# A change to a kernel

A Trainium2 kernel in Tile for eight cores. Each change is traced through the code before it is run; then its result is given, and at the end why.

## The inputs

From the reference program:

~~~python
D_MODEL = 1024
BATCH = 1
SEQ = 1024
DEPTH = 1
CHUNK = 64
Q_BLOCK = 128
PLE_DIM = 256
GLA_HEADS = 4
GLA_DK = D_MODEL // 8
GLA_DV = D_MODEL // 4
GLA_LOWRANK = 16
GLA_TAU = 16.0
SB_HEADS = 8
SB_DH = D_MODEL // 8
GLA_QK = GLA_HEADS * GLA_DK
GLA_V = GLA_HEADS * GLA_DV
SB_W = SB_HEADS * SB_DH
EPS = 1e-6
kernel_name = "hybrid_gla_stickbreak_gated_block"
_drawn_inputs = setup_float32
def setup_float32(seed: int = 0) -> dict:
    key = jax.random.key(0)
    ks = jax.random.split(key, 16)
    d_in = _d_in()
    f32 = jnp.float32
    def nrm(k, shape, fan_in):
        return jax.random.normal(k, shape, f32) * (fan_in ** -0.5)
    def gain(k, shape):
        return 1.0 + 0.05 * jax.random.normal(k, shape, f32)
    return {
        "x": jax.random.normal(ks[0], (BATCH, SEQ, D_MODEL), f32),
        "p": jax.random.normal(ks[1], (DEPTH, BATCH, SEQ, PLE_DIM), f32),
        "g_mix": gain(ks[2], (DEPTH, D_MODEL)),
        "w_in": nrm(ks[3], (DEPTH, D_MODEL, d_in), D_MODEL),
        "w_alpha": nrm(ks[4], (DEPTH, GLA_LOWRANK, GLA_QK), GLA_LOWRANK),
        "b_alpha": 0.5 + 0.1 * jax.random.normal(ks[5], (DEPTH, GLA_QK), f32),
        "g_gla_out": gain(ks[6], (DEPTH, GLA_HEADS, GLA_DV)),
        "w_out_gla": nrm(ks[7], (DEPTH, GLA_V, D_MODEL), GLA_V),
        "w_out_sb": nrm(ks[8], (DEPTH, SB_W, D_MODEL), SB_W),
        "w_out": nrm(ks[9], (DEPTH, D_MODEL, D_MODEL), D_MODEL),
        "g_ple": gain(ks[10], (DEPTH, D_MODEL)),
        "w_ple_gate": nrm(ks[11], (DEPTH, D_MODEL, D_MODEL), D_MODEL),
        "w_ple": nrm(ks[12], (DEPTH, PLE_DIM, D_MODEL), PLE_DIM),
        "g_final": gain(ks[13], (D_MODEL,)),
    }
def setup_float32(seed=0):
    import zlib
    import numpy as np
    out = dict(_drawn_inputs(seed))
    spreads = {}
    factors = {'b_alpha': 4.586, 'g_gla_out': 3.976, 'g_ple': 20.903}
    for name, (base, spread) in spreads.items():
        noise = np.random.default_rng([zlib.crc32(name.encode()), seed]).standard_normal(out[name].shape)
        drawn = base * np.exp(spread * noise) if base else spread * noise
        out[name] = __import__('jax').numpy.asarray(drawn.astype(out[name].dtype))
    for name, factor in factors.items():
        out[name] = (out[name] * factor).astype(out[name].dtype)
    return out
def setup_inputs():
    return {k: jnp.asarray(v).astype(jnp.bfloat16) for k, v in setup_float32(0).items()}
~~~

## The kernel

This version passes the check below. Parts that the changes do not touch are left out, as marked.

~~~python
import numpy as np
import concourse.bass as bass
import concourse.tile as tile
from concourse import libnrt, mybir
from concourse.masks import make_identity
from concourse.kernels.custom_comms.mesh import (
    tile_mesh_allgather_device,
    tile_mesh_alltoall_device,
)
BF = mybir.dt.bfloat16
F16 = mybir.dt.float16
F32 = mybir.dt.float32
ACTF = mybir.ActivationFunctionType
ALU = mybir.AluOpType
GROUPS = [list(range(8))]
EPS = 1e-6
CLAMP = 40.0
OFF_QA, OFF_KA, OFF_VA, OFF_LR, OFF_GA = 0, 512, 1024, 2048, 2064
OFF_QB, OFF_KB, OFF_VB, OFF_GB, OFF_M = 3088, 4112, 5136, 6160, 7184
def input_shard_spec():
    pair = ("core_a", "core_b")
    return {
        "w_alpha": (None, None, pair),
        "b_alpha": (None, pair),
        "g_gla_out": (None, pair, None),
    }
def kernel(tc, ins, outs):
# ... lines 28 to 37 left out
    with ExitStack() as st:
        cp = st.enter_context(tc.sbuf_pool(name="const", bufs=1))
        wp = st.enter_context(tc.sbuf_pool(name="wts", bufs=1))
        big = st.enter_context(tc.sbuf_pool(name="big", bufs=1))
        KB = 1024
        RX, RM, RH, RW, RT = 0, 16 * KB, 48 * KB, 64 * KB, 86 * KB
        RB = 94 * KB
        sp = st.enter_context(tc.sbuf_pool(name="sp", bufs=1))
        sb = st.enter_context(tc.sbuf_pool(name="sb", bufs=3))
        pacc = st.enter_context(tc.psum_pool(name="pacc", bufs=3))
        pz = st.enter_context(tc.psum_pool(name="pz", bufs=4))
        po = st.enter_context(tc.psum_pool(name="po", bufs=1))
        xt = []
        def xload(i):
            t = big.tile([128, 1024], BF, name=f"xt{i}", offset=RX + i * 2 * KB)
            nc.sync.dma_start(out=t[:], in_=x_d[i * 128:(i + 1) * 128, :])
            xt.append(t)
        wnext = [RW]
        def wload(off, n, name):
            t = big.tile([128, 8, n], BF, name=name, offset=wnext[0])
            wnext[0] += 16 * n
            nc.sync.dma_start(out=t[:], in_=w_in[:, :, bass.ds(off, n)])
            return t
        prow = cp.tile([19, 128], BF, name="prow")
        xload(0)
        xload(1)
        nc.gpsimd.dma_start(out=prow[0:8, :], in_=ins["g_mix"][0].rearrange("(k p) -> k p", p=128))
        nc.gpsimd.dma_start(out=prow[8:16, :], in_=ins["g_ple"][0].rearrange("(k p) -> k p", p=128))
        nc.gpsimd.dma_start(out=prow[16:17, :], in_=ins["b_alpha"][:, :])
        nc.gpsimd.dma_start(out=prow[17:19, :], in_=ins["g_gla_out"][0, 0].rearrange("(b p) -> b p", p=128))
# ... lines 68 to 78 left out
        wlr = wp.tile([128, 8, 16], BF, name="wlr")
        nc.sync.dma_start(out=wlr[:], in_=w_in[:, :, OFF_LR:OFF_LR + 16])
        wal = wp.tile([16, 128], BF, name="wal")
        nc.sync.dma_start(out=wal[:], in_=ins["w_alpha"][0])
        wka = wload(OFF_KA + head * 128, 128, "wka")
        wva = wload(OFF_VA + head * 256, 256, "wva")
        wqa = wload(OFF_QA + head * 128, 128, "wqa")
        x_own = sp.tile([128, 1024], BF, name="x_own")
        p_own = sp.tile([128, 256], BF, name="p_own")
        for a in range(2):
            nc.sync.dma_start(out=x_own[a * 64:(a + 1) * 64, :], in_=x_d[bass.ds(pid * 64 + a * 512, 64), :])
            nc.sync.dma_start(out=p_own[a * 64:(a + 1) * 64, :], in_=p_d[bass.ds(pid * 64 + a * 512, 64), :])
        flag_t = nc.inline_tensor(np.tile(np.array([[0.0], [1.0]], np.float32), (4, 128)).reshape(8, 128), name="flagtab")
        flag = cp.tile([128, 1], F32, name="flag")
        nc.sync.dma_start(out=flag[:], in_=flag_t[bass.ds(pid, 1), :].rearrange("o p -> p o"))
        wm = big.tile([128, 8, 2048], BF, name="wm", offset=RM)
        nc.sync.dma_start(out=wm[:], in_=w_in[:, :, OFF_M:OFF_M + 2048])
        def wfull(key, name, k=8, off=None):
            t = wp.tile([128, k, 1024], BF, name=name) if off is None else big.tile([128, k, 1024], BF, name=name, offset=off)
            nc.sync.dma_start(out=t[:], in_=ins[key][0].rearrange("(k p) c -> p k c", p=128))
            return t
        wpl = wfull("w_ple", "wpl", 2)
        wos = wfull("w_out_sb", "wos")
        gfin = cp.tile([128, 1024], BF, name="gfin")
        nc.sync.dma_start(out=gfin[:], in_=ins["g_final"][:].unsqueeze(0).to_broadcast([128, 1024]))
        ident = cp.tile([128, 128], BF, name="ident")
        make_identity(nc, ident[:])
        mhalf = cp.tile([128, 1], F32, name="mhalf")
        nc.gpsimd.memset(mhalf[:], -0.5)
        identf = cp.tile([128, 128], F32, name="identf")
        nc.gpsimd.tensor_copy(out=identf[:], in_=ident[:])
        onesm = cp.tile([128, 128], F32, name="onesm")
        nc.gpsimd.memset(onesm[:], 1.0)
        nc.scalar.preload_act_table_set("sigmoid_and_others")
        ptp = pz.tile([128, 8, 128], BF, name="pt", tag="z")
        nc.tensor.transpose(ptp[:, 0, 0:20][:, 0:19], prow[:], ident[0:19, 0:19])
        pcol = cp.tile([128, 19], F32, name="pcol")
        nc.vector.tensor_copy(out=pcol[:], in_=ptp[:, 0, 0:19])
        gm, gple, bal, gg = pcol[:, 0:8], pcol[:, 8:16], pcol[:, 16:17], pcol[:, 17:19]
        NOSYNC = mybir.DependencyInfo(mybir.DependencyClass.NoSync, mybir.DependencyReason.DATA)
        def after(inst, *prev):
            for q in prev:
                tc.add_manual_dep(inst.ins, q.ins.name, NOSYNC, reason="activation table order")
            return inst
        sig_insts, exp_insts, pre = [], [], []
        def act_el(**kw):
            i = after(nc.scalar.activation(**kw), pre[0])
            exp_insts.append(i)
            return i
        def rms_rs(src, name, n=1024):
            junk = sb.tile([128, 1024], BF, name="junk", bufs=1)
            ss = sb.tile([128, 1], F32, name="ss", bufs=4)
            nc.scalar.activation(out=junk[:], in_=src, func=ACTF.Square, accum_out=ss[:])
            rs = sb.tile([128, 1], F32, name="rs", bufs=4)
            nc.gpsimd.tensor_scalar(out=rs[:], in0=ss[:], scalar1=1.0 / n, scalar2=EPS, op0=ALU.mult, op1=ALU.add)
            nc.gpsimd.tensor_tensor(out=rs[:], in0=rs[:], in1=mhalf[:], op=ALU.pow)
            return rs
        def transpose_to(dst, src, gain):
            pt = pz.tile([128, 8, 128], BF, name="pt", tag="z")
            for k in range(8):
                nc.tensor.transpose(pt[:, k, :], src[:, k * 128:(k + 1) * 128], ident[:])
            if gain is None:
                nc.vector.tensor_copy(out=dst, in_=pt[:])
            else:
                nc.vector.tensor_tensor(out=dst, in0=pt[:], in1=gain.unsqueeze(2).to_broadcast([128, 8, 128]), op=ALU.mult)
        hT = big.tile([128, 8, 1024], BF, name="hT", offset=RH)
        hTo = sp.tile([128, 8, 128], BF, name="hTo")
        def norm_tile(src, dst):
            rs = rms_rs(src[:], "x")
            xn = big.tile([128, 1024], BF, name="xn", offset=RW + 4 * KB)
            nc.vector.tensor_scalar(out=xn[:], in0=src[:], scalar1=rs[:], scalar2=None, op0=ALU.mult)
            transpose_to(dst, xn, gm)
        ssx = cp.tile([128, 8], F32, name="ssx")
        rsn = cp.tile([128, 8], F32, name="rsn")
        rsB = sp.tile([128, 1024], F32, name="rsB")
        def raw_tile(i):
            transpose_to(hT[:, :, i * 128:(i + 1) * 128], xt[i], gm)
            junk = sb.tile([128, 1024], BF, name="junk", bufs=1)
            nc.scalar.activation(out=junk[:], in_=xt[i][:], func=ACTF.Square, accum_out=ssx[:, i:i + 1])
        def rs_half(hf):
            sl = slice(hf * 4, hf * 4 + 4)
            nc.gpsimd.tensor_scalar(out=rsn[:, sl], in0=ssx[:, sl], scalar1=1.0 / 1024, scalar2=EPS, op0=ALU.mult, op1=ALU.add)
            nc.gpsimd.tensor_tensor(out=rsn[:, sl], in0=rsn[:, sl], in1=mhalf[:].to_broadcast([128, 4]), op=ALU.pow)
            dg = sb.tile([128, 4, 128], F32, name="dg", tag="zc", bufs=4)
            nc.gpsimd.tensor_tensor(out=dg[:], in0=identf[:].unsqueeze(1).to_broadcast([128, 4, 128]),
                                    in1=rsn[:, sl].unsqueeze(2).to_broadcast([128, 4, 128]), op=ALU.mult)
            ps = pacc.tile([128, 512], F32, name="acc")
            nc.tensor.matmul(ps[:], lhsT=onesm[:], rhs=dg[:].rearrange("p a b -> p (a b)"), start=True, stop=True)
            nc.vector.tensor_copy(out=rsB[:, hf * 512:(hf + 1) * 512], in_=ps[:])
        def projT(w, col, m, src, lo, n=512):
            ps = pacc.tile([128, 512], F32, name="acc")
            for k in range(8):
                nc.tensor.matmul(ps[:m, :n], lhsT=w[:, k, col:col + m], rhs=src[:, k, lo:lo + n],
                                 start=(k == 0), stop=(k == 7))
            return ps
        xoff = [RX]
        def xtmp(name):
            t = big.tile([128, 512], F32, name=name, offset=xoff[0])
            xoff[0] += 2 * KB
            return t
        def silu_from(ps, rsb, gain, name):
            g = xtmp(name + "_g")
            nc.vector.tensor_tensor(out=g[:], in0=ps, in1=rsb, op=ALU.mult)
            e = xtmp(name + "_e")
            sig_insts.append(nc.scalar.activation(out=e[:], in_=g[:], func=ACTF.Sigmoid))
            r = sp.tile([128, 512], BF, name=name)
            if gain is None:
                nc.gpsimd.tensor_tensor(out=r[:], in0=g[:], in1=e[:], op=ALU.mult)
            else:
                nc.vector.scalar_tensor_tensor(out=r[:], in0=g[:], scalar=gain, in1=e[:], op0=ALU.mult, op1=ALU.mult)
            return r
        scale = 128.0 ** -0.5
        sgb, sga = [], []
        qTb = sp.tile([128, 1024], BF, name="qTb")
        kTb = sp.tile([128, 1024], BF, name="kTb")
        def sb_gate(hf):
            sl = slice(hf * 512, (hf + 1) * 512)
            ps = projT(wgb, 0, 128, hT, hf * 512)
            sgb.append(silu_from(ps[:], rsB[:, sl], None, f"sgb{hf}"))
        def sb_k(hf):
            sl = slice(hf * 512, (hf + 1) * 512)
            ps = projT(wkb, 0, 128, hT, hf * 512)
            nc.vector.tensor_tensor(out=kTb[:, sl], in0=ps[:], in1=rsB[:, sl], op=ALU.mult)
        def sb_q(hf):
            sl = slice(hf * 512, (hf + 1) * 512)
            ps = projT(wqb, 0, 128, hT, hf * 512)
            nc.vector.scalar_tensor_tensor(out=qTb[:, sl], in0=ps[:], scalar=scale, in1=rsB[:, sl], op0=ALU.mult, op1=ALU.mult)
        for i in range(4):
            raw_tile(i)
# ... lines 208 to 215 left out
        ntri = cp.tile([128, 128], F16, name="ntri")
# ... lines 217 to 219 left out
        nones = cp.tile([128, 128], F16, name="nones")
        nc.gpsimd.memset(nones[:], -1.0)
        ones = cp.tile([128, 128], BF, name="ones")
        nc.gpsimd.memset(ones[:], 1.0)
        m01 = cp.tile([128, 128], F16, name="m01")
# ... lines 225 to 227 left out
        mneg = cp.tile([128, 128], BF, name="mneg")
# ... lines 229 to 231 left out
        mpast = cp.tile([128, 4, 128], mybir.dt.int8, name="mpast")
        mfut = cp.tile([128, 4, 128], mybir.dt.int8, name="mfut")
        tm = sb.tile([128, 4, 128], BF, name="tm", tag="q2", bufs=2)
# ... lines 235 to 239 left out
        tm2 = sb.tile([128, 4, 128], BF, name="tm2", tag="q2", bufs=2)
# ... lines 241 to 245 left out
        rmask = cp.tile([128, 8, 64], F32, name="rmask")
        nc.gpsimd.memset(rmask[:], 1.0)
        nc.gpsimd.memset(rmask[:, :, 0:1], 0.0)
        epsb = cp.tile([128, 1], F32, name="epsb")
        nc.gpsimd.memset(epsb[:], EPS)
        oneb = cp.tile([128, 1], F32, name="oneb")
        nc.gpsimd.memset(oneb[:], 1.0)
        hTh = big.tile([128, 8, 512], BF, name="hTh", offset=RT)
        nc.vector.tensor_copy(out=hTh[:], in_=hT[:, :, bass.ds((vpid % 2) * 512, 512)])
        rsBh = sp.tile([128, 512], F32, name="rsBh")
        nc.vector.tensor_copy(out=rsBh[:], in_=rsB[:, bass.ds((vpid % 2) * 512, 512)])
        rsnh = cp.tile([128, 4], F32, name="rsnh")
        nc.vector.tensor_copy(out=rsnh[:], in_=rsn[:, bass.ds((vpid % 2) * 4, 4)])
        for b in range(2):
            ps = projT(wga, b * 128, 128, hTh, 0)
            sga.append(silu_from(ps[:], rsBh[:], gg[:, b:b + 1], f"sga{b}"))
        pre.append(after(nc.scalar.preload_act_table_set("natural_log_exp_and_others"), *sig_insts))
        sb_k(1)
        sb_q(1)
        vb = sp.tile([128, 8, 128], BF, name="vb")
        for b2 in range(2):
            ps = pacc.tile([128, 512], F32, name="acc")
            for bb in range(4):
                b = b2 * 4 + bb
                for k in range(8):
                    nc.tensor.matmul(ps[:, bb * 128:(bb + 1) * 128], lhsT=hT[:, k, b * 128:(b + 1) * 128],
                                     rhs=wvb[:, k, :], start=(k == 0 and bb == 0), stop=(k == 7), skip_group_check=True)
            nc.vector.tensor_tensor(out=vb[:, b2 * 4:b2 * 4 + 4, :], in0=ps[:].rearrange("p (a b) -> p a b", b=128),
                                    in1=rsn[:, b2 * 4:b2 * 4 + 4].unsqueeze(2).to_broadcast([128, 4, 128]), op=ALU.mult)
        sendB = sp.tile([128, 8, 128], BF, name="sendB")
        sendA = sp.tile([128, 8, 128], BF, name="sendA")
        for g in range(2):
            oT = po.tile([128, 512], F32, name="oT")
            lacc = sb.tile([128, 512], F16, name="lacc", tag="lacc", bufs=2)
            nc.gpsimd.memset(lacc[:], 0.0)
            jmax = 4 * g + 3
            for j in range(jmax, -1, -1):
# ... lines 283 to 286 left out
                z = pz.tile([128, 512], F32, name="z", tag="z")
                kj = kTb[:, j * 128:(j + 1) * 128]
                nc.tensor.matmul(z[:, :n], lhsT=kj, rhs=qTb[:, t0:t0 + n], start=True, stop=True, skip_group_check=True)
                zc = sb.tile([128, 512], F32, name="zc", tag="zc", bufs=4)
# ... lines 291 to 293 left out
                L = sb.tile([128, 512], F16, name="L", tag="L", bufs=3)
# ... lines 295 to 301 left out
                w = sb.tile([128, 512], BF, name="w", tag="w", bufs=2)
                act_el(out=w[:, :n], in_=z[:, :n], func=ACTF.Exp)
                if j > 0:
                    nc.gpsimd.tensor_tensor(out=lacc[:, o0:o0 + n], in0=lacc[:, o0:o0 + n], in1=L[:, :n], op=ALU.add)
                nc.tensor.matmul(oT[:, o0:o0 + n], lhsT=vb[:, j, :], rhs=w[:, :n], start=(j == jmax), stop=(j == 0),
                                 skip_group_check=True)
            s = sgb[g]
            nc.vector.tensor_tensor(out=sendB[:, :, g * 64:64 + g * 64], in0=oT[:].rearrange("p (s t) -> p s t", t=64),
                                    in1=s[:].rearrange("p (s t) -> p s t", t=64), op=ALU.mult)
        recvB = big.tile([128, 8, 128], BF, name="recvB", offset=RB)
        tile_mesh_alltoall_device(tc, recvB[:], sendB[:], replica_groups=GROUPS)
        def softplus_neg(u, bias):
            xoff[0] = RX
            ny = xtmp("ny")
            nc.vector.tensor_scalar(out=ny[:], in0=u, scalar1=-1.0, scalar2=bias, op0=ALU.mult, op1=ALU.add)
            zc = xtmp("nzc")
            nc.vector.tensor_scalar(out=zc[:], in0=ny[:], scalar1=CLAMP, scalar2=None, op0=ALU.min)
            act_el(out=zc[:], in_=zc[:], func=ACTF.Exp)
            act_el(out=zc[:], in_=zc[:], func=ACTF.Ln, bias=oneb[:])
            spt = xtmp("spt")
            nc.vector.tensor_tensor(out=spt[:], in0=zc[:], in1=ny[:], op=ALU.max)
            return spt
        nbal = cp.tile([128, 1], F32, name="nbal")
        nc.gpsimd.tensor_scalar(out=nbal[:], in0=bal, scalar1=-1.0, scalar2=None, op0=ALU.mult)
        ps = projT(wlr, 0, 16, hTh, 0)
        lrT = sp.tile([16, 512], BF, name="lrT")
        nc.vector.tensor_tensor(out=lrT[:], in0=ps[:16, :], in1=rsBh[:16, :], op=ALU.mult)
        ups = pacc.tile([128, 512], F32, name="acc")
        nc.tensor.matmul(ups[:], lhsT=wal[:], rhs=lrT[:], start=True, stop=True)
        spt = softplus_neg(ups[:], nbal[:])
        cs = big.tile([128, 8, 64], F32, name="cs", offset=RX + 8 * KB)
# ... lines 333 to 335 left out
        eb = sp.tile([128, 8, 64], F32, name="eb")
        enb = sp.tile([128, 8, 64], F32, name="enb")
# ... lines 338 to 341 left out
        ctot = cp.tile([128, 8], F32, name="ctot")
        nc.vector.tensor_copy(out=ctot[:], in_=cs[:, :, 63])
        cinc = cp.tile([128, 9], F32, name="cinc")
        nc.vector.memset(cinc[:, 0:1], 0.0)
        onesf = cp.tile([128, 8], F32, name="onesf")
# ... lines 347 to 349 left out
        dpre = cp.tile([128, 8], F32, name="dpre")
        act_el(out=dpre[:], in_=cinc[:, 0:8], func=ACTF.Exp, scale=-1.0 / 16)
        ebr = big.tile([128, 512], F32, name="ebr", offset=RX + 10 * KB)
        enbr = big.tile([128, 512], F32, name="enbr", offset=RX + 12 * KB)
# ... lines 354 to 356 left out
        kd = sp.tile([128, 512], BF, name="kd")
        ki = sp.tile([128, 512], BF, name="ki")
        nc.vector.tensor_tensor(out=kd[:], in0=kps[:], in1=enbr[:], op=ALU.mult)
        nc.vector.tensor_tensor(out=ki[:], in0=kps[:], in1=ebr[:], op=ALU.mult)
        ke = sp.tile([128, 8, 64], BF, name="ke")
# ... lines 362 to 364 left out
        keT = sp.tile([128, 2, 4, 128], BF, name="keT")
        nc.gpsimd.memset(keT[:], 0.0)
        ptk = pz.tile([128, 8, 128], BF, name="pt", tag="z")
        for b in range(4):
            nc.tensor.transpose(ptk[:, b, :], ke2[:, b * 128:(b + 1) * 128], ident[:])
        for cc in range(2):
            nc.vector.tensor_copy(out=keT[cc * 64:(cc + 1) * 64, cc], in_=ptk[cc * 64:(cc + 1) * 64, 0:4, :])
        va = sp.tile([128, 4, 256], BF, name="va")
        for b2 in range(2):
            ps = pacc.tile([128, 512], F32, name="acc")
            for bb in range(2):
                b = b2 * 2 + bb
                for k in range(8):
                    nc.tensor.matmul(ps[:, bb * 256:(bb + 1) * 256], lhsT=hTh[:, k, b * 128:(b + 1) * 128],
                                     rhs=wva[:, k, :], start=(k == 0 and bb == 0), stop=(k == 7), skip_group_check=True)
            for bb in range(2):
# ... lines 381 to 383 left out
        Sb = sp.tile([128, 9, 256], BF, name="Sb")
        for c2 in range(4):
            kv = pacc.tile([128, 512], F32, name="acc")
            for cc in range(2):
                nc.tensor.matmul(kv[:, cc * 256:(cc + 1) * 256], lhsT=keT[:, cc, c2, :],
                                 rhs=va[:, c2, :], start=True, stop=True, skip_group_check=True)
            for cc in range(2):
                n = c2 * 2 + cc
                Sn = sb.tile([128, 256], F32, name="Sn", bufs=3)
                if n == 0:
                    nc.vector.tensor_copy(out=Sn[:], in_=kv[:, 0:256])
                else:
                    nc.vector.scalar_tensor_tensor(out=Sn[:], in0=Sf[0][:], scalar=eb[:, n, 63:64],
                                                   in1=kv[:, cc * 256:(cc + 1) * 256], op0=ALU.mult, op1=ALU.add)
                nc.gpsimd.tensor_copy(out=Sb[:, n + 1, :], in_=Sn[:])
                Sf[0] = Sn
        st_all = sp.tile([128, 8, 256], BF, name="st_all")
        st_mine = sp.tile([128, 256], BF, name="st_mine")
        nc.gpsimd.tensor_copy(out=st_mine[:], in_=Sb[:, 8, :])
        tile_mesh_allgather_device(tc, st_all[:], st_mine[:], "R p f -> S p R f", replica_groups=GROUPS)
        qps = projT(wqa, 0, 128, hTh, 0)
        qd = sp.tile([128, 512], BF, name="qd")
        qi = sp.tile([128, 512], BF, name="qi")
        qD = sp.tile([128, 8, 64], BF, name="qD")
        nc.vector.scalar_tensor_tensor(out=qd[:], in0=qps[:], scalar=scale, in1=ebr[:], op0=ALU.mult, op1=ALU.mult)
        nc.vector.scalar_tensor_tensor(out=qi[:], in0=qps[:], scalar=scale, in1=enbr[:], op0=ALU.mult, op1=ALU.mult)
        nc.vector.tensor_tensor(out=qD[:], in0=qd[:].rearrange("p (a b) -> p a b", b=64),
                                in1=dpre[:].unsqueeze(2).to_broadcast([128, 8, 64]), op=ALU.mult)
        attn = sp.tile([128, 4, 128], BF, name="attn")
        nc.gpsimd.memset(attn[:], 0.0)
        for (kk, qq, mm) in ((kd, qd, mpast), (ki, qi, mfut)):
            pp = pacc.tile([128, 512], F32, name="acc")
            for b in range(4):
                nc.tensor.matmul(pp[:, b * 128:(b + 1) * 128], lhsT=kk[:, b * 128:(b + 1) * 128],
                                 rhs=qq[:, b * 128:(b + 1) * 128], start=True, stop=True, skip_group_check=True)
            nc.vector.copy_predicated(out=attn[:].rearrange("p a b -> p (a b)"),
                                      mask=mm[:].rearrange("p a b -> p (a b)"), data=pp[:])
        s8 = sp.tile([128, 256], BF, name="s8")
        nc.vector.tensor_scalar(out=s8[:].unsqueeze(1), in0=st_all[:, bass.ds((vpid // 2) * 2, 1), :], scalar1=flag[:], scalar2=None, op0=ALU.mult)
        ops = []
        sq = []
        for b in range(2):
            o = pacc.tile([128, 512], F32, name="acc")
# ... lines 427 to 429 left out
            for n in range(1, 8):
                nc.tensor.matmul(o[:, n * 64:(n + 1) * 64], lhsT=Sb[:, n, b * 128:(b + 1) * 128],
                                 rhs=qd[:, n * 64:(n + 1) * 64], start=False, stop=False, skip_group_check=True)
            nc.tensor.matmul(o[:], lhsT=s8[:, b * 128:(b + 1) * 128], rhs=qD[:].rearrange("p a b -> p (a b)"),
                             start=False, stop=True, skip_group_check=True)
            q2 = sb.tile([128, 512], BF, name="q2", bufs=2)
            nc.scalar.activation(out=q2[:], in_=o[:], func=ACTF.Square)
            of = sb.tile([128, 512], F32, name="of", tag="t32", bufs=4)
            nc.vector.tensor_tensor(out=of[:], in0=o[:], in1=sga[b][:], op=ALU.mult)
            ops.append(of)
            sq.append(q2)
        ssp = pacc.tile([128, 512], F32, name="acc")
        for b in range(2):
            nc.tensor.matmul(ssp[:], lhsT=ones[:], rhs=sq[b][:], start=(b == 0), stop=(b == 1))
        rsg = sb.tile([128, 512], F32, name="rsg", tag="t32", bufs=4)
        act_el(out=rsg[:], in_=ssp[:], func=ACTF.Ln, scale=1.0 / 256, bias=epsb[:])
        act_el(out=rsg[:], in_=rsg[:], func=ACTF.Exp, scale=-0.5)
        for b in range(2):
            nc.vector.tensor_tensor(out=sendA[:, :, b * 64:(b + 1) * 64], in0=ops[b][:].rearrange("p (s t) -> p s t", t=64),
                                    in1=rsg[:].rearrange("p (s t) -> p s t", t=64), op=ALU.mult)
        recvA = big.tile([128, 8, 128], BF, name="recvA", offset=RB + 2 * KB)
        tile_mesh_alltoall_device(tc, recvA[:], sendA[:], replica_groups=GROUPS)
        norm_tile(x_own, hTo[:])
        sm = big.tile([128, 4, 512], BF, name="sm", offset=RW + 8 * KB)
        for q in (2, 3, 0, 1):
            ps = pacc.tile([128, 512], F32, name="acc")
            for k in range(8):
                nc.tensor.matmul(ps[:], lhsT=hTo[:, k, :], rhs=wm[:, k, q * 512:(q + 1) * 512], start=(k == 0), stop=(k == 7))
            nc.vector.tensor_copy(out=sm[:, q, :], in_=ps[:])
        pT = sp.tile([128, 2, 128], BF, name="pT")
        pt = pz.tile([128, 8, 128], BF, name="pt", tag="z")
        for k in range(2):
            nc.tensor.transpose(pt[:, k, :], p_own[:, k * 128:(k + 1) * 128], ident[:])
        nc.vector.tensor_copy(out=pT[:], in_=pt[:, 0:2, :])
        ple = big.tile([128, 1024], BF, name="ple", offset=RW + 20 * KB)
        for hf in range(2):
            ps = pacc.tile([128, 512], F32, name="acc")
# ... lines 467 to 469 left out
        wo = wfull("w_out", "wo", off=RH)
        wog = wfull("w_out_gla", "wog", off=RX)
        wpg = wfull("w_ple_gate", "wpg", off=RM)
        rA = big.tile([128, 4, 2, 2, 64], BF, name="rA", offset=RT)
# ... lines 474 to 478 left out
        mg = big.tile([128, 1024], BF, name="mg", offset=RW + 12 * KB)
        mgT = big.tile([128, 8, 128], BF, name="mgT", offset=RW + 14 * KB)
        uT = big.tile([128, 8, 128], BF, name="uT", offset=RW + 18 * KB)
        t2s = []
        for hf in range(2):
            sl = slice(hf * 512, (hf + 1) * 512)
            pb = pacc.tile([128, 512], F32, name="acc")
            for k in range(8):
                nc.tensor.matmul(pb[:], lhsT=recvB[:, k, :], rhs=wos[:, k, sl], start=(k == 0), stop=(k == 7))
            t2 = sb.tile([128, 512], F32, name="t2", tag="t32", bufs=4)
            nc.vector.tensor_tensor(out=t2[:], in0=pb[:], in1=sm[:, 2 + hf, :], op=ALU.mult)
            t2s.append(t2)
        for hf in range(2):
            sl = slice(hf * 512, (hf + 1) * 512)
            pa = pacc.tile([128, 512], F32, name="acc")
            for k in range(8):
                h, b = k // 2, k % 2
                nc.tensor.matmul(pa[:], lhsT=rA[:, h, b, :, :].rearrange("p a t -> p (a t)"), rhs=wog[:, k, sl],
                                 start=(k == 0), stop=(k == 7))
            t1 = sb.tile([128, 512], F32, name="t1", tag="t32", bufs=4)
            nc.vector.tensor_tensor(out=t1[:], in0=pa[:], in1=sm[:, hf, :], op=ALU.mult)
            nc.vector.tensor_tensor(out=mg[:, sl], in0=t1[:], in1=t2s[hf][:], op=ALU.add)
        def transpose_half(dst, src, hf, gain):
            pt = pz.tile([128, 8, 128], BF, name="pt", tag="z")
            for k in range(4):
                nc.tensor.transpose(pt[:, k, :], src[:, (hf * 4 + k) * 128:(hf * 4 + k + 1) * 128], ident[:])
            if gain is None:
                nc.vector.tensor_copy(out=dst[:, hf * 4:hf * 4 + 4, :], in_=pt[:, 0:4, :])
            else:
                nc.vector.tensor_tensor(out=dst[:, hf * 4:hf * 4 + 4, :], in0=pt[:, 0:4, :],
                                        in1=gain[:, hf * 4:hf * 4 + 4].unsqueeze(2).to_broadcast([128, 4, 128]), op=ALU.mult)
        def two_half_mm(srcT, src, w, gain):
            ps = [pz.tile([128, 512], F32, name="z", tag="z") for _ in range(2)]
            for kh in range(2):
                transpose_half(srcT, src, kh, gain)
                for hf in range(2):
                    for k in range(kh * 4, kh * 4 + 4):
                        nc.tensor.matmul(ps[hf][:], lhsT=srcT[:, k, :], rhs=w[:, k, hf * 512:(hf + 1) * 512],
                                         start=(k == 0), stop=(k == 7), skip_group_check=True)
            return ps
        x1 = big.tile([128, 1024], F32, name="x1", offset=RW)
        xb = big.tile([128, 1024], BF, name="xb", offset=RW + 16 * KB)
        x2 = big.tile([128, 1024], F32, name="x2", offset=RW + 4 * KB)
        ps = two_half_mm(mgT, mg, wo, None)
        for hf in range(2):
            sl = slice(hf * 512, (hf + 1) * 512)
            nc.vector.tensor_tensor(out=xb[:, sl], in0=ps[hf][:], in1=x_own[:, sl], op=ALU.add)
            nc.vector.tensor_tensor(out=x1[:, sl], in0=ps[hf][:], in1=x_own[:, sl], op=ALU.add)
        rs = rms_rs(x1[:], "x1")
        ps = two_half_mm(uT, xb, wpg, gple)
        s2 = cp.tile([128, 2], F32, name="s2")
        for hf in range(2):
            sl = slice(hf * 512, (hf + 1) * 512)
            e = sb.tile([128, 512], F32, name="sig", tag="t32", bufs=4)
            nc.scalar.activation(out=e[:], in_=ps[hf][:], func=ACTF.Sigmoid, scale=rs[:])
            nc.vector.tensor_tensor(out=e[:], in0=e[:], in1=ple[:, sl], op=ALU.mult)
            nc.vector.tensor_tensor(out=x2[:, sl], in0=e[:], in1=x1[:, sl], op=ALU.add)
            junk = sb.tile([128, 1024], BF, name="junk", bufs=1)
            nc.scalar.activation(out=junk[:, 0:512], in_=x2[:, sl], func=ACTF.Square, accum_out=s2[:, hf:hf + 1])
        ss2 = cp.tile([128, 1], F32, name="ss2")
        nc.vector.tensor_tensor(out=ss2[:], in0=s2[:, 0:1], in1=s2[:, 1:2], op=ALU.add)
        rs2 = cp.tile([128, 1], F32, name="rs2")
        nc.gpsimd.tensor_scalar(out=rs2[:], in0=ss2[:], scalar1=1.0 / 1024, scalar2=EPS, op0=ALU.mult, op1=ALU.add)
        nc.gpsimd.tensor_tensor(out=rs2[:], in0=rs2[:], in1=mhalf[:], op=ALU.pow)
        yo = big.tile([128, 1024], BF, name="yo", offset=RT + 6 * KB)
        for hf in range(2):
            sl = slice(hf * 512, (hf + 1) * 512)
            nc.vector.scalar_tensor_tensor(out=yo[:, sl], in0=x2[:, sl], scalar=rs2[:], in1=gfin[:, sl], op0=ALU.mult, op1=ALU.mult)
        yall = big.tile([128, 8, 1024], BF, name="yall", offset=RM + 16 * KB)
        o4 = out[0].rearrange("(a r j) d -> a j r d", a=2, j=64)
        with tc.collective(replica_groups=GROUPS, shared_outs=[yall[:]], sems=2) as cc:
            for arm in tc.SwitchCoreId([mybir.EngineType.Pool], n=128):
                r = arm.logical % 8
                node0 = arm.logical - r
# ... lines 553 to 573 left out
~~~

## The check

Each version is built for the chip and then run in the instruction-level simulator with its race detector on. The run must end, and the outputs must be finite and agree with the reference within bounds. A version can fail by a data race, a semaphore race, a deadlock, NaN or inf, wrong values, a read of memory that it has not written, or a refusal by the build. The simulator fills memory that was never written with NaN and refuses most reads of bytes that still belong to an earlier tile. Tile gives a tile its slot at its first write; tiles of one tag take their slots in the order in which the code first writes them, while other ready work may be reordered; a deadlock over slots is found when the kernel is built.

## Change 1, to the kernel above

~~~diff
--- before.py
+++ after.py
@@ -58,13 +58,11 @@
             wnext[0] += 16 * n
             nc.sync.dma_start(out=t[:], in_=w_in[:, :, bass.ds(off, n)])
             return t
-        prow = cp.tile([19, 128], BF, name="prow")
+        pm = cp.tile([8, 128], BF, name="pm")
+        prow = cp.tile([11, 128], BF, name="prow")
         xload(0)
+        nc.sync.dma_start(out=pm[:], in_=ins["g_mix"][0].rearrange("(k p) -> k p", p=128))
         xload(1)
-        nc.gpsimd.dma_start(out=prow[0:8, :], in_=ins["g_mix"][0].rearrange("(k p) -> k p", p=128))
-        nc.gpsimd.dma_start(out=prow[8:16, :], in_=ins["g_ple"][0].rearrange("(k p) -> k p", p=128))
-        nc.gpsimd.dma_start(out=prow[16:17, :], in_=ins["b_alpha"][:, :])
-        nc.gpsimd.dma_start(out=prow[17:19, :], in_=ins["g_gla_out"][0, 0].rearrange("(b p) -> b p", p=128))
         xload(2)
         xload(3)
         wgb = wload(OFF_GB + pid * 128, 128, "wgb")
@@ -83,6 +81,9 @@
         wka = wload(OFF_KA + head * 128, 128, "wka")
         wva = wload(OFF_VA + head * 256, 256, "wva")
         wqa = wload(OFF_QA + head * 128, 128, "wqa")
+        nc.sync.dma_start(out=prow[0:8, :], in_=ins["g_ple"][0].rearrange("(k p) -> k p", p=128))
+        nc.sync.dma_start(out=prow[8:9, :], in_=ins["b_alpha"][:, :])
+        nc.sync.dma_start(out=prow[9:11, :], in_=ins["g_gla_out"][0, 0].rearrange("(b p) -> b p", p=128))
         x_own = sp.tile([128, 1024], BF, name="x_own")
         p_own = sp.tile([128, 256], BF, name="p_own")
         for a in range(2):
@@ -110,11 +111,12 @@
         onesm = cp.tile([128, 128], F32, name="onesm")
         nc.gpsimd.memset(onesm[:], 1.0)
         nc.scalar.preload_act_table_set("sigmoid_and_others")
-        ptp = pz.tile([128, 8, 128], BF, name="pt", tag="z")
-        nc.tensor.transpose(ptp[:, 0, 0:20][:, 0:19], prow[:], ident[0:19, 0:19])
-        pcol = cp.tile([128, 19], F32, name="pcol")
-        nc.vector.tensor_copy(out=pcol[:], in_=ptp[:, 0, 0:19])
-        gm, gple, bal, gg = pcol[:, 0:8], pcol[:, 8:16], pcol[:, 16:17], pcol[:, 17:19]
+        def rows_to_cols(rows, n, name):
+            pt = pz.tile([128, 8, 128], BF, name="pt", tag="z")
+            nc.tensor.transpose(pt[:, 0, 0:(n + 1) // 2 * 2][:, 0:n], rows[:], ident[0:n, 0:n])
+            c = cp.tile([128, n], F32, name=name)
+            nc.vector.tensor_copy(out=c[:], in_=pt[:, 0, 0:n])
+            return c
         NOSYNC = mybir.DependencyInfo(mybir.DependencyClass.NoSync, mybir.DependencyReason.DATA)
         def after(inst, *prev):
             for q in prev:
@@ -203,6 +205,7 @@
             sl = slice(hf * 512, (hf + 1) * 512)
             ps = projT(wqb, 0, 128, hT, hf * 512)
             nc.vector.scalar_tensor_tensor(out=qTb[:, sl], in0=ps[:], scalar=scale, in1=rsB[:, sl], op0=ALU.mult, op1=ALU.mult)
+        gm = rows_to_cols(pm, 8, "gm")
         for i in range(4):
             raw_tile(i)
         rs_half(0)
@@ -250,6 +253,8 @@
         nc.gpsimd.memset(epsb[:], EPS)
         oneb = cp.tile([128, 1], F32, name="oneb")
         nc.gpsimd.memset(oneb[:], 1.0)
+        pcol = rows_to_cols(prow, 11, "pcol")
+        gple, bal, gg = pcol[:, 0:8], pcol[:, 8:9], pcol[:, 9:11]
         hTh = big.tile([128, 8, 512], BF, name="hTh", offset=RT)
         nc.vector.tensor_copy(out=hTh[:], in_=hT[:, :, bass.ds((vpid % 2) * 512, 512)])
         rsBh = sp.tile([128, 512], F32, name="rsBh")
@@ -263,7 +268,7 @@
         sb_k(1)
         sb_q(1)
         vb = sp.tile([128, 8, 128], BF, name="vb")
-        for b2 in range(2):
+        def sb_v(b2):
             ps = pacc.tile([128, 512], F32, name="acc")
             for bb in range(4):
                 b = b2 * 4 + bb
@@ -274,7 +279,7 @@
                                     in1=rsn[:, b2 * 4:b2 * 4 + 4].unsqueeze(2).to_broadcast([128, 4, 128]), op=ALU.mult)
         sendB = sp.tile([128, 8, 128], BF, name="sendB")
         sendA = sp.tile([128, 8, 128], BF, name="sendA")
-        for g in range(2):
+        def sb_attend(g):
             oT = po.tile([128, 512], F32, name="oT")
             lacc = sb.tile([128, 512], F16, name="lacc", tag="lacc", bufs=2)
             nc.gpsimd.memset(lacc[:], 0.0)
@@ -308,8 +313,14 @@
             s = sgb[g]
             nc.vector.tensor_tensor(out=sendB[:, :, g * 64:64 + g * 64], in0=oT[:].rearrange("p (s t) -> p s t", t=64),
                                     in1=s[:].rearrange("p (s t) -> p s t", t=64), op=ALU.mult)
-        recvB = big.tile([128, 8, 128], BF, name="recvB", offset=RB)
-        tile_mesh_alltoall_device(tc, recvB[:], sendB[:], replica_groups=GROUPS)
+        sm = big.tile([128, 4, 512], BF, name="sm", offset=RW + 8 * KB)
+        def m_proj(q):
+            ps = pacc.tile([128, 512], F32, name="acc")
+            for k in range(8):
+                nc.tensor.matmul(ps[:], lhsT=hTo[:, k, :], rhs=wm[:, k, q * 512:(q + 1) * 512], start=(k == 0), stop=(k == 7))
+            nc.vector.tensor_copy(out=sm[:, q, :], in_=ps[:])
+        sb_v(0)
+        sb_attend(0)
         def softplus_neg(u, bias):
             xoff[0] = RX
             ny = xtmp("ny")
@@ -324,7 +335,7 @@
         nbal = cp.tile([128, 1], F32, name="nbal")
         nc.gpsimd.tensor_scalar(out=nbal[:], in0=bal, scalar1=-1.0, scalar2=None, op0=ALU.mult)
         ps = projT(wlr, 0, 16, hTh, 0)
-        lrT = sp.tile([16, 512], BF, name="lrT")
+        lrT = big.tile([16, 512], BF, name="lrT", offset=RX + 14 * KB)
         nc.vector.tensor_tensor(out=lrT[:], in0=ps[:16, :], in1=rsBh[:16, :], op=ALU.mult)
         ups = pacc.tile([128, 512], F32, name="acc")
         nc.tensor.matmul(ups[:], lhsT=wal[:], rhs=lrT[:], start=True, stop=True)
@@ -369,6 +380,7 @@
             nc.tensor.transpose(ptk[:, b, :], ke2[:, b * 128:(b + 1) * 128], ident[:])
         for cc in range(2):
             nc.vector.tensor_copy(out=keT[cc * 64:(cc + 1) * 64, cc], in_=ptk[cc * 64:(cc + 1) * 64, 0:4, :])
+        sb_v(1)
         va = sp.tile([128, 4, 256], BF, name="va")
         for b2 in range(2):
             ps = pacc.tile([128, 512], F32, name="acc")
@@ -389,7 +401,7 @@
                                  rhs=va[:, c2, :], start=True, stop=True, skip_group_check=True)
             for cc in range(2):
                 n = c2 * 2 + cc
-                Sn = sb.tile([128, 256], F32, name="Sn", bufs=3)
+                Sn = sb.tile([128, 256], F32, name="Sn", bufs=2)
                 if n == 0:
                     nc.vector.tensor_copy(out=Sn[:], in_=kv[:, 0:256])
                 else:
@@ -401,6 +413,9 @@
         st_mine = sp.tile([128, 256], BF, name="st_mine")
         nc.gpsimd.tensor_copy(out=st_mine[:], in_=Sb[:, 8, :])
         tile_mesh_allgather_device(tc, st_all[:], st_mine[:], "R p f -> S p R f", replica_groups=GROUPS)
+        sb_attend(1)
+        recvB = big.tile([128, 8, 128], BF, name="recvB", offset=RB)
+        tile_mesh_alltoall_device(tc, recvB[:], sendB[:], replica_groups=GROUPS)
         qps = projT(wqa, 0, 128, hTh, 0)
         qd = sp.tile([128, 512], BF, name="qd")
         qi = sp.tile([128, 512], BF, name="qi")
@@ -418,6 +433,9 @@
                                  rhs=qq[:, b * 128:(b + 1) * 128], start=True, stop=True, skip_group_check=True)
             nc.vector.copy_predicated(out=attn[:].rearrange("p a b -> p (a b)"),
                                       mask=mm[:].rearrange("p a b -> p (a b)"), data=pp[:])
+        norm_tile(x_own, hTo[:])
+        m_proj(2)
+        m_proj(3)
         s8 = sp.tile([128, 256], BF, name="s8")
         nc.vector.tensor_scalar(out=s8[:].unsqueeze(1), in0=st_all[:, bass.ds((vpid // 2) * 2, 1), :], scalar1=flag[:], scalar2=None, op0=ALU.mult)
         ops = []
@@ -434,14 +452,14 @@
                              start=False, stop=True, skip_group_check=True)
             q2 = sb.tile([128, 512], BF, name="q2", bufs=2)
             nc.scalar.activation(out=q2[:], in_=o[:], func=ACTF.Square)
-            of = sb.tile([128, 512], F32, name="of", tag="t32", bufs=4)
+            of = sb.tile([128, 512], F32, name="of", tag="t32", bufs=3)
             nc.vector.tensor_tensor(out=of[:], in0=o[:], in1=sga[b][:], op=ALU.mult)
             ops.append(of)
             sq.append(q2)
         ssp = pacc.tile([128, 512], F32, name="acc")
         for b in range(2):
             nc.tensor.matmul(ssp[:], lhsT=ones[:], rhs=sq[b][:], start=(b == 0), stop=(b == 1))
-        rsg = sb.tile([128, 512], F32, name="rsg", tag="t32", bufs=4)
+        rsg = sb.tile([128, 512], F32, name="rsg", tag="t32", bufs=3)
         act_el(out=rsg[:], in_=ssp[:], func=ACTF.Ln, scale=1.0 / 256, bias=epsb[:])
         act_el(out=rsg[:], in_=rsg[:], func=ACTF.Exp, scale=-0.5)
         for b in range(2):
@@ -449,13 +467,8 @@
                                     in1=rsg[:].rearrange("p (s t) -> p s t", t=64), op=ALU.mult)
         recvA = big.tile([128, 8, 128], BF, name="recvA", offset=RB + 2 * KB)
         tile_mesh_alltoall_device(tc, recvA[:], sendA[:], replica_groups=GROUPS)
-        norm_tile(x_own, hTo[:])
-        sm = big.tile([128, 4, 512], BF, name="sm", offset=RW + 8 * KB)
-        for q in (2, 3, 0, 1):
-            ps = pacc.tile([128, 512], F32, name="acc")
-            for k in range(8):
-                nc.tensor.matmul(ps[:], lhsT=hTo[:, k, :], rhs=wm[:, k, q * 512:(q + 1) * 512], start=(k == 0), stop=(k == 7))
-            nc.vector.tensor_copy(out=sm[:, q, :], in_=ps[:])
+        m_proj(0)
+        m_proj(1)
         pT = sp.tile([128, 2, 128], BF, name="pT")
         pt = pz.tile([128, 8, 128], BF, name="pt", tag="z")
         for k in range(2):
@@ -485,65 +498,91 @@
             pb = pacc.tile([128, 512], F32, name="acc")
             for k in range(8):
                 nc.tensor.matmul(pb[:], lhsT=recvB[:, k, :], rhs=wos[:, k, sl], start=(k == 0), stop=(k == 7))
-            t2 = sb.tile([128, 512], F32, name="t2", tag="t32", bufs=4)
+            t2 = big.tile([128, 512], F32, name=f"t2{hf}", offset=RW + (4 + 2 * hf) * KB)
             nc.vector.tensor_tensor(out=t2[:], in0=pb[:], in1=sm[:, 2 + hf, :], op=ALU.mult)
             t2s.append(t2)
+        qs = [slice(q * 256, (q + 1) * 256) for q in range(4)]
+        def banks():
+            return [pz.tile([128, 512], F32, name="z", tag="z") for _ in range(2)]
+        def quarter(ps, q):
+            return ps[q // 2][:, (q % 2) * 256:(q % 2) * 256 + 256]
+        def mm(ps, q, ks, lhs, w, fresh):
+            for k in ks:
+                nc.tensor.matmul(quarter(ps, q), lhsT=lhs(k), rhs=w[:, k, qs[q]],
+                                 start=(fresh and k == 0 and q % 2 == 0), stop=(k == 7), skip_group_check=True)
+        def transpose_q(dst, src, q, gain):
+            pt = pacc.tile([128, 2, 128], BF, name="ptq", tag="acc")
+            for k in range(2):
+                nc.tensor.transpose(pt[:, k, :], src[:, (q * 2 + k) * 128:(q * 2 + k + 1) * 128], ident[:])
+            if gain is None:
+                nc.scalar.copy(out=dst[:, q * 2:q * 2 + 2, :], in_=pt[:])
+            else:
+                nc.vector.tensor_tensor(out=dst[:, q * 2:q * 2 + 2, :], in0=pt[:],
+                                        in1=gain[:, q * 2:q * 2 + 2].unsqueeze(2).to_broadcast([128, 2, 128]), op=ALU.mult)
+        def chained(ps, srcT, src, w, gain, fresh, done):
+            L = lambda k: srcT[:, k, :]
+            for q in range(4):
+                mm(ps, q, (0, 1), L, w, fresh)
+            transpose_q(srcT, src, 2, gain)
+            for q in range(4):
+                mm(ps, q, (2, 3), L, w, fresh)
+            transpose_q(srcT, src, 3, gain)
+            for q in range(2):
+                mm(ps, q, (4, 5), L, w, fresh)
+            for q in range(2):
+                mm(ps, q, (6, 7), L, w, fresh)
+                done(q)
+            for q in range(2, 4):
+                mm(ps, q, (4, 5, 6, 7), L, w, fresh)
+                done(q)
+        x1 = banks()
         for hf in range(2):
-            sl = slice(hf * 512, (hf + 1) * 512)
-            pa = pacc.tile([128, 512], F32, name="acc")
-            for k in range(8):
-                h, b = k // 2, k % 2
-                nc.tensor.matmul(pa[:], lhsT=rA[:, h, b, :, :].rearrange("p a t -> p (a t)"), rhs=wog[:, k, sl],
-                                 start=(k == 0), stop=(k == 7))
-            t1 = sb.tile([128, 512], F32, name="t1", tag="t32", bufs=4)
-            nc.vector.tensor_tensor(out=t1[:], in0=pa[:], in1=sm[:, hf, :], op=ALU.mult)
-            nc.vector.tensor_tensor(out=mg[:, sl], in0=t1[:], in1=t2s[hf][:], op=ALU.add)
-        def transpose_half(dst, src, hf, gain):
-            pt = pz.tile([128, 8, 128], BF, name="pt", tag="z")
-            for k in range(4):
-                nc.tensor.transpose(pt[:, k, :], src[:, (hf * 4 + k) * 128:(hf * 4 + k + 1) * 128], ident[:])
-            if gain is None:
-                nc.vector.tensor_copy(out=dst[:, hf * 4:hf * 4 + 4, :], in_=pt[:, 0:4, :])
-            else:
-                nc.vector.tensor_tensor(out=dst[:, hf * 4:hf * 4 + 4, :], in0=pt[:, 0:4, :],
-                                        in1=gain[:, hf * 4:hf * 4 + 4].unsqueeze(2).to_broadcast([128, 4, 128]), op=ALU.mult)
-        def two_half_mm(srcT, src, w, gain):
-            ps = [pz.tile([128, 512], F32, name="z", tag="z") for _ in range(2)]
-            for kh in range(2):
-                transpose_half(srcT, src, kh, gain)
-                for hf in range(2):
-                    for k in range(kh * 4, kh * 4 + 4):
-                        nc.tensor.matmul(ps[hf][:], lhsT=srcT[:, k, :], rhs=w[:, k, hf * 512:(hf + 1) * 512],
-                                         start=(k == 0), stop=(k == 7), skip_group_check=True)
-            return ps
-        x1 = big.tile([128, 1024], F32, name="x1", offset=RW)
+            nc.tensor.matmul(x1[hf][:], lhsT=ident[:], rhs=x_own[:, hf * 512:(hf + 1) * 512], start=True, stop=False,
+                             skip_group_check=True)
         xb = big.tile([128, 1024], BF, name="xb", offset=RW + 16 * KB)
         x2 = big.tile([128, 1024], F32, name="x2", offset=RW + 4 * KB)
-        ps = two_half_mm(mgT, mg, wo, None)
-        for hf in range(2):
-            sl = slice(hf * 512, (hf + 1) * 512)
-            nc.vector.tensor_tensor(out=xb[:, sl], in0=ps[hf][:], in1=x_own[:, sl], op=ALU.add)
-            nc.vector.tensor_tensor(out=x1[:, sl], in0=ps[hf][:], in1=x_own[:, sl], op=ALU.add)
-        rs = rms_rs(x1[:], "x1")
-        ps = two_half_mm(uT, xb, wpg, gple)
-        s2 = cp.tile([128, 2], F32, name="s2")
-        for hf in range(2):
-            sl = slice(hf * 512, (hf + 1) * 512)
-            e = sb.tile([128, 512], F32, name="sig", tag="t32", bufs=4)
-            nc.scalar.activation(out=e[:], in_=ps[hf][:], func=ACTF.Sigmoid, scale=rs[:])
-            nc.vector.tensor_tensor(out=e[:], in0=e[:], in1=ple[:, sl], op=ALU.mult)
-            nc.vector.tensor_tensor(out=x2[:, sl], in0=e[:], in1=x1[:, sl], op=ALU.add)
+        x2g = big.tile([128, 1024], F32, name="x2g", offset=RW)
+        yo = big.tile([128, 1024], BF, name="yo", offset=RT + 6 * KB)
+        s1 = cp.tile([128, 4], F32, name="s1")
+        s2 = cp.tile([128, 4], F32, name="s2")
+        def sumsq(src, acc):
             junk = sb.tile([128, 1024], BF, name="junk", bufs=1)
-            nc.scalar.activation(out=junk[:, 0:512], in_=x2[:, sl], func=ACTF.Square, accum_out=s2[:, hf:hf + 1])
-        ss2 = cp.tile([128, 1], F32, name="ss2")
-        nc.vector.tensor_tensor(out=ss2[:], in0=s2[:, 0:1], in1=s2[:, 1:2], op=ALU.add)
-        rs2 = cp.tile([128, 1], F32, name="rs2")
-        nc.gpsimd.tensor_scalar(out=rs2[:], in0=ss2[:], scalar1=1.0 / 1024, scalar2=EPS, op0=ALU.mult, op1=ALU.add)
-        nc.gpsimd.tensor_tensor(out=rs2[:], in0=rs2[:], in1=mhalf[:], op=ALU.pow)
-        yo = big.tile([128, 1024], BF, name="yo", offset=RT + 6 * KB)
-        for hf in range(2):
-            sl = slice(hf * 512, (hf + 1) * 512)
-            nc.vector.scalar_tensor_tensor(out=yo[:, sl], in0=x2[:, sl], scalar=rs2[:], in1=gfin[:, sl], op0=ALU.mult, op1=ALU.mult)
+            nc.scalar.activation(out=junk[:, 0:256], in_=src, func=ACTF.Square, scale=1.0 / 32, accum_out=acc)
+        def rsqrt4(parts, name):
+            t = cp.tile([128, 1], F32, name=name)
+            nc.vector.tensor_reduce(out=t[:], in_=parts[:], op=ALU.add, axis=mybir.AxisListType.X)
+            nc.gpsimd.tensor_scalar(out=t[:], in0=t[:], scalar1=EPS, scalar2=-0.5, op0=ALU.add, op1=ALU.pow)
+            return t
+        def x1_done(q):
+            nc.vector.tensor_copy(out=xb[:, qs[q]], in_=quarter(x1, q))
+            sumsq(quarter(x1, q), s1[:, q:q + 1])
+            if q >= 2:
+                transpose_q(uT, xb, q - 2, gple)
+        with tc.manual_schedule(engines={mybir.EngineType.PE}):
+            pa = banks()
+            for q in range(4):
+                mm(pa, q, range(8), lambda k: rA[:, k // 2, k % 2, :, :].rearrange("p a t -> p (a t)"), wog, True)
+                c = slice((q % 2) * 256, (q % 2) * 256 + 256)
+                t1 = sb.tile([128, 256], F32, name="t1", tag="qt", bufs=3)
+                nc.vector.tensor_tensor(out=t1[:], in0=quarter(pa, q), in1=sm[:, q // 2, c], op=ALU.mult)
+                nc.vector.tensor_tensor(out=mg[:, qs[q]], in0=t1[:], in1=t2s[q // 2][:, c], op=ALU.add)
+                if q >= 2:
+                    transpose_q(mgT, mg, q - 2, None)
+            chained(x1, mgT, mg, wo, None, False, x1_done)
+            pg = banks()
+            rs1 = rsqrt4(s1, "rs1")
+            def gate_done(q):
+                e = sb.tile([128, 256], F32, name="e", tag="qt", bufs=3)
+                nc.scalar.activation(out=e[:], in_=quarter(pg, q), func=ACTF.Sigmoid, scale=rs1[:])
+                nc.vector.tensor_tensor(out=e[:], in0=e[:], in1=ple[:, qs[q]], op=ALU.mult)
+                nc.vector.tensor_tensor(out=x2[:, qs[q]], in0=e[:], in1=quarter(x1, q), op=ALU.add)
+                sumsq(x2[:, qs[q]], s2[:, q:q + 1])
+                eng = nc.vector if q == 3 else nc.gpsimd
+                eng.tensor_tensor(out=x2g[:, qs[q]], in0=x2[:, qs[q]], in1=gfin[:, qs[q]], op=ALU.mult)
+            chained(pg, uT, xb, wpg, gple, True, gate_done)
+        rs2 = rsqrt4(s2, "rs2")
+        nc.vector.tensor_scalar(out=yo[:, 0:512], in0=x2g[:, 0:512], scalar1=rs2[:], scalar2=None, op0=ALU.mult)
+        nc.scalar.mul(out=yo[:, 512:1024], in_=x2g[:, 512:1024], mul=rs2[:])
         yall = big.tile([128, 8, 1024], BF, name="yall", offset=RM + 16 * KB)
         o4 = out[0].rearrange("(a r j) d -> a j r d", a=2, j=64)
         with tc.collective(replica_groups=GROUPS, shared_outs=[yall[:]], sems=2) as cc:
~~~

### Trace

1. The hunks, in the diff's order.
 - Parameter rows: `prow` [19,128] becomes `pm` [8,128] plus `prow` [11,128]; the loads move from the gpsimd queue to sync.
 - `ptp`/`pcol` become `rows_to_cols` on PSUM tag `z`, called for `gm` before `raw_tile` and for `pcol` before `hTh`.
 - The `vb` and attention loops become `sb_v` and `sb_attend`. `sm` is declared early and `m_proj` is new.
 - `sb_v(0)` and `sb_attend(0)` run first; `sb_v(1)` comes after `keT`; `sb_attend(1)` and the `recvB` exchange come after the allgather.
 - `lrT` moves to `RX + 14 * KB`. `Sn` goes to 2 slots, `t32` to 3.
 - `norm_tile`, `m_proj(2)` and `m_proj(3)` move ahead of `s8`.
 - `t2` moves to RW+4/6 KB.
 - The tail is rewritten: quarters of 256 columns, `x1` held in PSUM, `manual_schedule` on PE, `x2g` at RW, tag `qt`.

2. Parameters. `pm` is filled by one DMA of 8 rows. `prow` is filled as rows 0:8, 8:9 and 9:11, so all 11 rows. For n=11, `(n + 1) // 2 * 2` is 12, sliced back to 11. The Trainium skill's PSUM page says that a 2-byte transpose writes pairs and pairs an odd last slot with zero, so slot 11 gets zero, and the copy reads only 0:11. `gple` 0:8, `bal` 8:9 and `gg` 9:11 match the rows loaded. `gm` is assigned before `for i in range(4): raw_tile(i)`, and `gg` before `sga`. The closures read these names only when called.

3. Does `sb_attend(0)` read an unwritten part of `vb`? With g=0, `jmax` is 3, so j=3..0 reads `vb[:, 0..3]`, and `sb_v(0)` writes `b2 * 4:b2 * 4 + 4`, that is 0:4. With g=1, j=7..0 needs blocks 4 to 7, written by `sb_v(1)` earlier in the code. `kTb` and `qTb` are complete after `sb_k(1)` and `sb_q(1)` (their first halves lie in omitted lines). `sendB` gets columns 0:64 and 64:128 before the exchange. The one `oT` slot frees when `sendB`'s multiply for g=0 has read it. Lines 283–301 are omitted in part; nothing is concluded from them.

4. Does the later attention meet reused bytes? `hT` at RH is read by `sb_v(1)`, and `wo` at `off=RH` is loaded well after that. `qTb`, `kTb`, `vb` and `sgb` are in `sp` with no explicit offset. The region RX is reused by softplus, but the printed attention lines name no RX tile.

5. `lrT` at RX+14 KB occupies 1 KiB. The gate scratch there reaches 14–16 KB at most (`sga1_e`, if `xoff` advances through the four gates), and its reader, the `silu_from` product, comes earlier. Afterwards `ny`, `nzc` and `spt` use 0–6 KB, `cs` 8–10, `ebr` 10–12 and `enbr` 12–14. None reaches 14, and `wog` over RX comes long after the `ups` matmul has read `lrT`.

6. `sm` is named early at RW+8..12 KB, where projection weights lie. Does it steal a weight that `sb_v(1)` still needs? The slot is taken at the first write, which is `m_proj(2)`, after `sb_v(1)`, the `va` loop and `qps`. All weights loaded through the printed `wload` calls have been read by then. `xn` at RW+4 KB is likewise written after them. `t2` at RW+4..8 follows the reads of `xn` by `transpose_to`, and `x2` at the same bytes follows the `mg` additions that read `t2s`. `x2g` at RW+0..4 overlaps only early weights.

7. Slots. `Sn` with 2: for n=2 the write needs the slot of n=0, whose readers are the n=1 `scalar_tensor_tensor` and the copy into `Sb`; both precede. `Sn` n=1, still being read, has the other slot. The printed `t32` users are now `of`, `of`, `rsg`: three tiles in three slots. `qt` holds a `t1` or `e` for one quarter and rotates. SBUF growth is 3 KiB for `qt` plus small tiles, against 2 KiB (`t32`), 1 KiB (`Sn`) and 1 KiB (`lrT`) given back, so there is no visible growth.

8. PSUM slots in the tail, tag `z`, four banks. `x1` takes two at the identity matmuls. `pa` takes the other two once the `pt` of `pT` has been copied. `pg` needs the `pa` banks. Can PE in fixed order wait for itself? `pa` is last read by `t1` for q=3, which depends only on PE work already issued; `pg` is first written after all of `chained(x1, ...)`. No cycle. `x1` stays live until `gate_done(3)`, and no third pair is requested. `transpose_q` takes tag `acc`, three slots, each evacuated by an ACT or DVE instruction whose inputs are already issued.

9. Accumulation bits. Each `x1` bank gets `start=True` over all 512 columns from the identity matmul, then `fresh=False` matmuls add. For `pg` and `pa`, `start` holds at k=0 with q=0 and q=2 only. For `pg` the order is q=0 k=0 (clears bank 0), k=1, q=1 k=0 (bits clear, overwrites), then q=2 k=0 clears bank 1. For `pa`, q=1 starts after q=0 has finished, without clearing. The PSUM page states exactly this rule: clear per bank, then overwrite where the bit is clear. The transposes lie in their own `acc` banks, so their clearing touches no sum.

10. Order of k in `chained`. `mgT` blocks 0..3 come from `transpose_q` 0 and 1, issued at q=2 and q=3 of `pa`; blocks 4,5 from `transpose_q(…, 2, …)`; 6,7 from 3. Every quarter receives k 0..7 once: q=0,1 as (0,1),(2,3),(4,5),(6,7), q=2,3 as (0,1),(2,3),(4..7). For `uT`, `x1_done(2)` transposes quarter 0 and `x1_done(3)` quarter 1, from `xb` columns already copied. Each source quarter is complete before its transpose.

11. Bank conflicts: `x1_done(0)` has DVE and ACT reading bank 0 just before PE writes q=1 in it. Both engines and PE access one tile, and same-bank accesses of different engines within a tensor are serialized by Tile. The fixed PE order does not remove those semaphores. In `gate_done`, ACT reads `pg` and DVE reads `x1`: different tiles, hence different banks.

12. Arithmetic. `scale=1.0 / 32` squared is 1/1024, so the sum in `s1` is the mean, and `rsqrt4` applies `+EPS` then power -0.5. `s1` has all four columns before `rs1`, and `s2` before `rs2`. The input x enters through an exact identity product. `x2g` times `rs2` equals the old x2·rs2·gfin, rounded to bf16 once.

13. Operand rules. GpSimd touches `x2`, `gfin`, `x2g` and `t`, all SBUF. Each DVE instruction has at most one PSUM tensor. `nc.scalar.mul(..., mul=rs2[:])` gives ACT a [128,1] scale; the ScalarE page lists per-partition scale operands as legal for ACTIVATE. Acceptance of the pointer by this helper and of `pow` in a GpSimd `tensor_scalar` is not printed. The names `mm` and `L` are rebound only after their earlier uses.

14. Collectives: allgather now precedes the B exchange on every core, and the A exchange comes after both. `recvB` and `recvA` occupy RB, which no other printed tile uses, and `s8` waits on the allgather's `st_all`. No core-dependent order appears.

15. Weighing: no fault is found. The riskiest new access is PE filling `x1` and `pg` quarters beside reads of the same bank, closed by `start=(fresh and k == 0 and q % 2 == 0)` and by the serialization per bank. The remaining doubt is the builder's acceptance of the new forms. The forecast is a pass.

Verdict before the run: it passes the check (chance of passing: 80 in 100).

### Result

The version was refused by the build.

~~~text
AssertionError: tensor_scalar on nc.gpsimd: op0=add and op1=pow must each be one of bypass, add, subtract, mult, max, min, is_equal, is_gt, is_ge, is_le, is_lt, the Pool engine's TENSOR_SCALAR op set (neuron-cc: NCC_IXCG966 "Instruction engine check failed (Pool)"; a bit-vector op pair is a Vector-engine-only form there, NCC_IBIR766). not_equal and the bit-vector ops run on nc.vector.tensor_scalar; divide, pow, mod and abs_max on neither engine's tensor_scalar
~~~

## Trying a fix

Step 13 left open whether `pow` in a GpSimd `tensor_scalar` is accepted; the build answers no. The message's op0=add and op1=pow are those of `rsqrt4`, `scalar1=EPS, scalar2=-0.5, op0=ALU.add, op1=ALU.pow`, and it rules `pow` out of `tensor_scalar` on both engines. The repair keeps the power in the kernel's passing form, a GpSimd `tensor_tensor` against `mhalf`, which holds -0.5, after a `tensor_scalar` that only adds EPS.

~~~diff
--- before.py
+++ after.py
@@ -552,5 +552,6 @@
             t = cp.tile([128, 1], F32, name=name)
             nc.vector.tensor_reduce(out=t[:], in_=parts[:], op=ALU.add, axis=mybir.AxisListType.X)
-            nc.gpsimd.tensor_scalar(out=t[:], in0=t[:], scalar1=EPS, scalar2=-0.5, op0=ALU.add, op1=ALU.pow)
+            nc.gpsimd.tensor_scalar(out=t[:], in0=t[:], scalar1=EPS, scalar2=None, op0=ALU.add)
+            nc.gpsimd.tensor_tensor(out=t[:], in0=t[:], in1=mhalf[:], op=ALU.pow)
             return t
         def x1_done(q):
~~~

Both calls of `rsqrt4` now use forms that the unchanged kernel already passes with: `tensor_scalar` with one operation and `scalar2=None`, and `tensor_tensor` with `pow` on `mhalf`. No tile or byte is added, and the in-place [128,1] steps stay on the same partitions. The refusal came before the rest of the tail was checked, so another fault may be hidden there: `nc.scalar.mul` with a tile, the fixed PE order, or the SBUF total. These keep the chance well below certain. Chance of passing: 72 in 100.

The patched version passed the check.

The run confirms that the form refused in `rsqrt4` was the only obstacle to this check: the EPS add and the power against `mhalf` now pass as two instructions, and the forecast's doubts about `nc.scalar.mul`, the PE order and space did not materialise. The patched version was not run on a chip. The patch cures the fault for the check. It gives up only the fused form, one more Pool instruction per call. No other printed `tensor_scalar` uses `pow`.

## Why change 1 failed

The deciding rule comes from the build's message: each op of a Pool `tensor_scalar` must be in that instruction's own set. It is a rule about form, so any call of `rsqrt4` is enough, and no schedule or data matters. Before the change these lines were protected because `tensor_scalar` held only `ALU.mult` and `ALU.add`, and the power had its own `tensor_tensor`. The change moved the `mult` into `scale=1.0 / 32` in `sumsq` and gave the free second place to the power.

On a chip. The build refuses this version, so no program exists and nothing reaches a chip.

The trace in hindsight. Step 15 went wrong. Step 13 had noted, correctly, that acceptance of `pow` in a GpSimd `tensor_scalar` is not printed; step 15 left that as residual doubt, named the PSUM accesses as the riskiest part and forecast a pass. Step 12 had checked only the arithmetic of the line.

The printed kernel gave a strong sign: `rms_rs`, `rs_half` and the `rs2` code before the change all pair a `tensor_scalar` of `mult` and `add` with a separate `tensor_tensor` on `pow`, and a constant tile `mhalf` exists to feed that second operand. Their `tensor_scalar` already uses both of its ops, so a second instruction was needed; but a second `tensor_scalar` with the immediate -0.5 would have needed no tile. Three sites that read the exponent from a tile instead point to a refused form. The op list itself is printed only in the message.

The patched version passed with the PSUM accesses of the tail unchanged, so the part that step 15 ranked as riskiest was sound under this check.

To carry over. When a change puts a new op into a `tensor_scalar`, by fusing two instructions or otherwise, check each op against that instruction's set on that engine; `pow` in `tensor_tensor` on GpSimd does not license `pow` in `tensor_scalar`.
